# A change to a kernel

A Trainium2 kernel in raw Bass. Each change is traced through the code before it is run; then its result is given, and at the end why.

## The inputs

From the reference program:

~~~python
D_MODEL = 1024
BATCH = 1
SEQ = 1024
DEPTH = 1
CHUNK = 64
Q_BLOCK = 128
HEAD_DIM = 64
N_HEADS_FOX = 8
N_HEADS_DSA = 8
IDX_HEADS = 8
IDX_DIM = 64
TOPK_MAX = 256
ROPE_THETA = 10000.0
N_GROUPS = 4
EXPERTS_PER_GROUP = 8
N_EXPERTS = N_GROUPS * EXPERTS_PER_GROUP
TOP_K_INNER = 2
D_EXPERT = 512
EPS = 1e-6
W_FOX = N_HEADS_FOX * HEAD_DIM
W_DSA = N_HEADS_DSA * HEAD_DIM
IN_SPLITS = (W_FOX, W_FOX, W_FOX, N_HEADS_FOX,
             W_DSA, HEAD_DIM, HEAD_DIM,
             IDX_HEADS * IDX_DIM, IDX_DIM, IDX_HEADS,
             D_MODEL, D_MODEL)
IN_COLS = 3 * W_FOX + N_HEADS_FOX + W_DSA + 2 * HEAD_DIM + IDX_HEADS * IDX_DIM + IDX_DIM + IDX_HEADS + 2 * D_MODEL
POOL_WINDOWS = (2, 4, 8, 16)
POOL_GROUPS = len(POOL_WINDOWS)
POOL_WIDTH = D_MODEL // 2
POOL_GROUP_DIM = POOL_WIDTH // POOL_GROUPS
RNN_WIDTH = D_MODEL
RNN_HEADS = 16
RNN_HEAD_DIM = RNN_WIDTH // RNN_HEADS
RNN_CONV = 4
LRU_C = 8.0
D_FF = 3 * D_MODEL
FFN_CONV = 3
PLE_DIM = 256
N_BRANCH = 2
def setup_inputs(seed=0):
    out = dict(first_inputs(seed))
    for name, value in second_inputs(seed + 1).items():
        if name != "x":
            out[name + "_2"] = value
    return out
def setup_inputs(seed=0):
    import zlib
    import numpy as np
    out = dict(_drawn_inputs(seed))
    spreads = {}
    factors = {'norm1_g': 4.293,
     'b_gate': 8.0,
     'qn_fox': 8.0,
     'kn_fox': 8.0,
     'qn_dsa': 8.0,
     'kn_dsa': 8.0,
     'router_b_grp': 33.189,
     'router_b_exp': 30.842,
     'b_rg_gates_2': 21.748,
     'ffn_conv_b_2': 5.176,
     'g_ple_gate_2': 8.0,
     'g_ple_post_2': 3.818,
     'norm2_g': 3.838,
     'g_mix_pre_2': 2.877,
     'g_mix_post_2': 3.319,
     'pool_scale_2': 3.786,
     'g_ffn_post_2': 3.512}
    for name, (base, spread) in spreads.items():
        noise = np.random.default_rng([zlib.crc32(name.encode()), seed]).standard_normal(out[name].shape)
        drawn = base * np.exp(spread * noise) if base else spread * noise
        out[name] = __import__('jax').numpy.asarray(drawn.astype(out[name].dtype))
    for name, factor in factors.items():
        out[name] = (out[name] * factor).astype(out[name].dtype)
    return out
~~~

## The kernel

This version passes the check below. Parts that the changes do not touch are left out, as marked.

~~~python
from contextlib import ExitStack
import numpy as np
import concourse.bass as bass
from concourse import mybir
F32 = mybir.dt.float32
F32R = mybir.dt.float32r
BF16 = mybir.dt.bfloat16
I32 = mybir.dt.int32
ACT = mybir.ActivationFunctionType
ALU = mybir.AluOpType
AX = mybir.AxisListType
ds = bass.ds
# ... lines 13 to 16 left out
NB = T // P
# ... lines 18 to 21 left out
EPS = 1e-6
# ... lines 23 to 64 left out
for _t, _tile in enumerate(VECTORS):
# ... lines 66 to 83 left out
def program(nc, A, out):
    alloc = nc.alloc_sbuf_tensor_at
    sems, suffix = {}, ""
    def S(name):
        if name not in sems:
            sems[name] = nc.alloc_semaphore(name=name + suffix)
        return sems[name]
# ... lines 91 to 110 left out
    TT = alloc("TT", [P, 4, T], F32, offset=o_t)
# ... lines 112 to 126 left out
    eps = small("eps", [P, 1])
    bs = small("bs", [P, 10, 8])
    att = small("att", [P, 4, 4])
    gq = small("gq", [P, 13])
# ... lines 131 to 147 left out
    QKD = alloc("QKD", [P, 12, T], F32, offset=o_b)
# ... lines 149 to 155 left out
    SQ = alloc("SQ", [P, 2, T], F32, offset=o_b + 90112)
# ... lines 157 to 250 left out
    Y = nc.alloc_psum_tensor("Y", [P, T], F32)
# ... lines 252 to 303 left out
    def load(sp, n, r, src, k=KD, m=P, first=False, part=0):
# ... lines 305 to 307 left out
    def load_run(sp, n0, n, src_of, k=KD):
# ... lines 309 to 312 left out
        ch = chain(pool, "pool")
# ... lines 314 to 321 left out
        ch = chain(pool, "pool")
# ... lines 323 to 348 left out
    def ada_rows(dve, ch, total, rows, k, to=None):
# ... lines 350 to 360 left out
    def _(pool):
        ch = chain(pool, "pool")
        for t, v in ((one, 1.0), (eps, EPS), (ident, 0.0), (identb, 0.0), (causb, 0.0), (strict, 1.0), (onesb, 1.0),
# ... lines 364 to 370 left out
        ch(pool.affine_select(out=causb[:], in_=causb[:], compare_op=ALU.is_ge, fill=NEG, base=0,
                              pattern=[[-1, P]], channel_multiplier=1))
        ch(pool.affine_select(out=strict[:], in_=strict[:], compare_op=ALU.is_gt, fill=0.0, base=0,
                              pattern=[[1, P]], channel_multiplier=-1))
        pool.sem_inc(S("setup"), 1)
    @block.sync
    def _(sp):
# ... lines 378 to 381 left out
        for t, tile in enumerate(VECTORS):
# ... lines 383 to 401 left out
    def _(pe):
        pe.wait_ge(S("setup"), 1)
        pe.wait_ge(S("c_in"), 16)
        pe.transpose(Y[:, 0:KD], crow[0:KD, :], ident[0:KD, 0:KD]).then_inc(S("setup"), 1)
# ... lines 406 to 416 left out
        for t, n in enumerate(VROWS):
            last = pe.transpose(Y[:, HALF + t * P:HALF + t * P + n], vrows[0:n, t, :], ident[0:n, 0:n])
# ... lines 419 to 421 left out
        for b in range(NB):
            last = pe.matmul(Y[:, b * P:(b + 1) * P], rootb[:, b, :], ident[:], start=True, stop=True)
# ... lines 424 to 428 left out
    def _(act):
        ch = chain(act, "act")
        act.dma_start(crow[0:KD, :], flat(A["c"]).rearrange("(j p) -> j p", p=P)).then_inc(S("c_in"), 16)
        act.wait_ge(S("setup"), 2)
        ch(act.activation(cact[:, 0, :], Y[:, 0:KD], ACT.Sigmoid))
# ... lines 434 to 438 left out
        ch(act.activation(bs[:, 1, :], bs[:, 0, :], ACT.Ln, scale=1.0 / D, bias=eps[:]))
# ... lines 440 to 447 left out
    def _(dve):
        ch = chain(dve, "dve")
        dve.wait_ge(S("setup"), 3)
        ch(dve.tensor_tensor(cact[:, 1, :], cact[:, 0, :], Y[:, 0:KD], ALU.mult))
# ... lines 452 to 461 left out
        ch(dve.tensor_scalar(mean, total, 1.0 / D, EPS, ALU.mult, ALU.add))
# ... lines 463 to 469 left out
        for t, n in enumerate(VROWS):
            ch(dve.tensor_copy(VEC[:, t * P:t * P + n], Y[:, HALF + t * P:HALF + t * P + n]))
# ... lines 472 to 480 left out
    def mean_square(tag, src, tmp, wait, summed=0):
# ... lines 482 to 507 left out
    def add_mean(pe, squares, first, last, done):
        for h in range(2):
            ins = pe.matmul(Y[:, h * HALF:(h + 1) * HALF], meanD[:], squares[:, h * HALF:(h + 1) * HALF],
                            start=first, stop=last)
        ins.then_inc(S(done), 1)
    def root(act, tag, r, mean_done):
        ch = chain(act, "act")
        act.wait_ge(S(mean_done[0]), mean_done[1])
        ch(act.activation(r, Y[:], ACT.Ln, bias=eps[:]))
        ch(act.activation(r, r, ACT.Exp, scale=-0.5))
        act.sem_inc(S(tag + "_root"), 1)
    def newton_step(dve, ch, tag, r, t, to=None):
        dve.wait_ge(S(tag + "_root"), 1)
        ch(dve.scalar_tensor_tensor(t, r, -0.5, r, ALU.mult, ALU.mult))
        ch(dve.scalar_tensor_tensor(t, Y[:], EPS, t, ALU.add, ALU.mult))
# ... lines 523 to 538 left out
    def mean_half(pe, h, squares, first, last, done):
        pe.matmul(Y[:, tokens(h)], meanD[:], squares[:, tokens(h)], start=first, stop=last).then_inc(done, 1)
    def root_half(act, tag, r, h, mean, done="_mean"):
        ch = chain(act, "act")
        act.wait_ge(S(tag + done), mean)
        ch(act.activation(r[:, tokens(h)], Y[:, tokens(h)], ACT.Ln, bias=eps[:]))
        ch(act.activation(r[:, tokens(h)], r[:, tokens(h)], ACT.Exp, scale=-0.5))
        act.sem_inc(S(tag + "_root"), 1)
    def newton_half(dve, ch, tag, r, t, h):
        r, t, y = r[:, tokens(h)], t[:, tokens(h)], Y[:, tokens(h)]
        dve.wait_ge(S(tag + "_root"), h + 1)
        ch(dve.scalar_tensor_tensor(t, r, -0.5, r, ALU.mult, ALU.mult))
        ch(dve.scalar_tensor_tensor(t, y, EPS, t, ALU.add, ALU.mult))
# ... lines 552 to 565 left out
    def normed(tag, src, rstd, gain, shift, dh, dl, wait, keep=False):
# ... lines 567 to 576 left out
                else:
                    low_part = dve.scalar_tensor_tensor(dl[:, m, :], src[:, m, :], shift(m), dh[:, m, :].bitcast(F32),
                                                        ALU.add, ALU.subtract)
                low_part.then_inc(S(tag + "_lo"), 1)
            wait(dve)
            scale(0)
            scale(1)
            for m in range(KD):
                if m + 2 < KD:
                    scale(m + 2)
                low(m)
        @block.scalar
        def _(act):
            for m in range(KD):
                act.wait_ge(S(tag + "_scaled"), m + 1)
                if keep:
                    chain(act, "act")(act.activation(src[:, m, :], src[:, m, :], ACT.Identity, bias=shift(m)))
                if shift is None or keep:
                    high_part = act.activation(dh[:, m, :], src[:, m, :], ACT.Copy)
                else:
                    high_part = act.activation(dh[:, m, :], src[:, m, :], ACT.Identity, bias=shift(m))
                high_part.then_inc(S(tag + "_hi"), 1)
    @block.vector
    def _(dve):
        ch = chain(dve, "dve")
        def scale(m):
            ch(dve.scalar_tensor_tensor(scaled[:, m, :], C[:, m, :], gm[:, 0, m:m + 1], Y[:], ALU.mult, ALU.mult))
            dve.sem_inc(S("n1_scaled"), 1)
        dve.wait_ge(S("n1_spread"), 1)
        dve.wait_ge(S("xT_done"), KD)
        scale(0)
        scale(1)
        dve.wait_ge(S("ada_cols"), 2)
        ch(dve.tensor_tensor(MOD[:, 0:8], acc[0][:, 0:8], vec("ada_b", 0, 8), ALU.add))
        dve.sem_inc(S("n1_shift"), 1)
        for m in range(KD):
            if m + 2 < KD:
                scale(m + 2)
            dve.wait_ge(S("n1_hi"), m + 1)
            dve.scalar_tensor_tensor(Al[:, m, :], scaled[:, m, :], MOD[:, m:m + 1], Ah[:, m, :].bitcast(F32),
                                     ALU.add, ALU.subtract).then_inc(S("n1_lo"), 1)
    @block.scalar
    def _(act):
        act.wait_ge(S("n1_spread"), 1)
        act.wait_ge(S("n1_shift"), 1)
        for m in range(KD):
            act.wait_ge(S("n1_scaled"), m + 1)
            act.activation(Ah[:, m, :], scaled[:, m, :], ACT.Identity, bias=MOD[:, m:m + 1]).then_inc(S("n1_hi"), 1)
    def rotate(dve, ch, x, swapped, tmp):
        ch(dve.tensor_tensor(tmp, x, TT[:, 0, :], ALU.mult))
        ch(dve.tensor_tensor(swapped, swapped, TT[:, 1, :], ALU.mult))
        ch(dve.tensor_tensor(x, tmp, swapped, ALU.add))
    def swap_halves(act, dst, src, done):
        for q in range(4):
            act.dma_start(dst[32 * q:32 * q + 32, :], src[32 * (q ^ 1):32 * (q ^ 1) + 32, :]).then_inc(done, 16)
    BY_ACT = (4, 7)
    SEARCH = 32
    roped = [IQ[:, j, :] for j in range(4)] + [IK[:]]
    SCb = [SC[:, SCO[b]:SCO[b] + SCW[b]] for b in range(NB)]
    row = lambda t, j: t[:, ds(j, 1), :].rearrange("p a n -> p (a n)")
    half = lambda h: slice(HD * (h % 2), HD * (h % 2) + HD)
# ... lines 638 to 643 stand in the diff
    for _g, (_j, _b, _c, _w) in enumerate(dot_pairs):
        for _e in range(2):
            relus_of[(_j, _b, _e)] = 2 * _g + _e + 1
    unit_at = {u: i for i, u in enumerate(index_units)}
    DOTS_FROM = 4
    def dots_after(tile):
        first = max(0, 2 * (KD * tile - DOTS_FROM))
        return first, min(len(dot_pairs), 2 * (KD * (tile + 1) - DOTS_FROM))
    @block.sync
    def _(sp):
        for n in (2, 3):
            load(sp, n, n % 2, W1[:, :, C_IQ + n * P:C_IQ + (n + 1) * P])
        load(sp, 4, 0, W1[:, :, C_IK:C_IK + HD], m=HD)
        load(sp, 4, 0, W1[:, :, C_DK:C_DK + HD], m=HD, part=HD, first=True)
        load(sp, 5, 1, W1[:, :, C_DV:C_DV + HD], m=HD)
        load(sp, 5, 1, W1[:, :, C_IW:C_IW + 8], m=8, part=HD, first=True)
        load(sp, 5, 1, W1[:, :, C_FL:C_FL + 8], m=8, part=HD + 8, first=True)
        def gate_out(j):
            sp.wait_ge(S("gate_done"), j + 1)
            sp.dma_start(gates1[j * P:(j + 1) * P, :], TT[:, 2 + j % 2, :]).then_inc(S(f"gates1_st{j % 2}"), 16)
        for j in range(16):
            load(sp, G0 + j, j % 2, W1[:, :, C_G + j * P:C_G + (j + 1) * P])
            if j == 3:
                sp.wait_ge(S("k_norm"), 4)
                swap_halves(sp, E[:, 7, :], KX[:], S("k_swapped"))
            if j >= 4:
                gate_out(j - 4)
        for j in range(4):
            load(sp, V0 + j, j % 2, W1[:, :, C_FV + j * P:C_FV + (j + 1) * P])
            gate_out(12 + j)
            if j == 0:
                sp.wait_ge(S("nF_done"), 1)
                sp.dma_start(nFd, nF[:]).then_inc(S("nF_st"), 16)
        for j, tile in enumerate(Q_TILES):
            c0 = C_DQ + (tile - 8) * P if tile >= 8 else C_FQ + tile * P
            load(sp, Q0 + j, j % 2, W1[:, :, c0:c0 + P])
    @block.gpsimd
    def _(pool):
        pool.wait_ge(S("ada_sum"), 1)
        for n in range(2):
            split(pool, n, n, landed[n], first=True, hi=whi0, lo=wlo0)
        pool.wait_ge(S("n1_lo"), 6)
        for n in range(2, Q0 + 12):
            split(pool, n, n % 2, landed[n], m=HD + 16 if n == 5 else P, first=n < 4)
    @block.tensor
    def _(pe):
        def rows_of(src, m, turned):
            for b in range(NB):
                last = pe.transpose(Y[:, b * P:b * P + m], src[0:m, b * P:(b + 1) * P], ident[0:m, 0:m])
            last.then_inc(S(turned), 1)
        def mean_of(src, bank, done):
            for h in range(2):
                last = pe.matmul(bank[:, h * HALF:(h + 1) * HALF], meanH[:], src[:, h * HALF:(h + 1) * HALF],
                                 start=True, stop=True)
            last.then_inc(S(done), 1)
        def dots(g):
            j, b, c, w = dot_pairs[g]
            if g == 0:
                pe.wait_ge(S("v_rows"), 1)
            if g == 1:
                pe.wait_ge(S("k_norm"), 4)
            if g >= 2:
                pe.wait_ge(S(f"dots_free{g % 2}"), 2 * (g // 2))
            for e in range(2):
                last = pe.matmul(two_banks[g % 2][:, e * HALF:e * HALF + w], IQ[half(e), j, b * P:(b + 1) * P],
                                 IK[half(e), c:c + w], start=True, stop=True)
            last.then_inc(S("dots"), 1)
        def between(n, k):
            if n == G0 and k == 1:
                pe.wait_ge(S("v_cols"), 1)
                rows_of(E[:, 5, :], HD + 16, "v_turned")
            if G0 <= n < G0 + 3:
                i = KD * (n - G0) + k - DOTS_FROM
                if i == 0:
                    pe.wait_ge(S("roped"), 5)
                for g in (2 * i, 2 * i + 1):
                    if 0 <= g < len(dot_pairs):
                        dots(g)
            if n == G0 + 5 and k == 3:
                pe.wait_ge(S("lf_done"), 1)
                pe.wait_ge(S("dots_free0"), len(dot_pairs))
                for b in range(NB):
                    o = Y[0:NH, b * P:(b + 1) * P]
                    last = pe.matmul(o, FZ[:, 2, b, :], incl[:], start=True, stop=(b == 0))
                    if b:
                        last = pe.matmul(o, FZ[:, 5, b, :], meanD[:], start=False, stop=True)
                last.then_inc(S("nF_sum"), 1)
            if V0 < n <= V0 + 4 and k == 2:
                j = n - V0 - 1
                pe.wait_ge(S("v_cols"), j + 2)
                if j == 0:
                    pe.wait_ge(S("nF_done"), 1)
                else:
                    pe.wait_ge(S("v_rows"), j + 1)
                rows_of(E[:, 4 + j % 2, :], P, "v_turned")
            if Q0 < n and k == 3:
                q_mean(n - Q0 - 1)
        def q_mean(j):
            pe.wait_ge(S("q_sq"), j + 1)
            if j == 0:
                pe.wait_ge(S("v_rows"), 5)
# ... lines 745 to 752 stand in the diff
        for j in range(KD):
            pe.wait_ge(S("n1_lo"), j + 1)
            for r in range(2):
                for h in range(2):
                    o, cols = acc[r][:, tokens(h)], tokens(h)
                    pe.matmul(o, whi0[:, r, j, :], Ah[:, j, cols], start=(j == 0), stop=False)
                    pe.matmul(o, whi0[:, r, j, :], Al[:, j, cols], start=False, stop=False)
                    last = pe.matmul(o, wlo0[:, r, j, :], Ah[:, j, cols], start=False, stop=(j == KD - 1))
                if j == KD - 1:
                    last.then_inc(w_used, 1)
        for n in range(2, Q0 + 12):
            product(pe, n, n % 2, Ah, Al, free=take(n % 2),
                    m=HD + 16 if n == 5 else P, after=lambda k, n=n: between(n, k))
            if n == 5:
                pe.wait_ge(S("k_norm"), 1)
                mean_of(SQ[:, 0, :], XX, "k_norm")
        q_mean(11)
    @block.scalar
    def _(act):
        ch = chain(act, "act")
        def out_of(n, *parts):
            act.wait_ge(w_used, n + 1)
            for dst, src, func, kw in parts:
                ch(act.activation(dst, src, func, **kw))
            act.sem_inc(acc_free[n % 2], 1)
        copy = lambda dst, src: (dst, src, ACT.Copy, {})
        for j in range(4):
            if j == 2:
                act.wait_ge(S("angles"), 1)
                ch(act.activation(trig[:, 3, :], trig[:, 1, :], ACT.Sin))
                ch(act.activation(TT[:, 0, :], trig[:, 2, :], ACT.Sin))
                act.sem_inc(S("angles"), 1)
                act.preload_act_table_set("natural_log_exp_and_others")
            out_of(j, copy(IQ[:, j, :], acc[j % 2][:]))
            if j >= 2:
                act.wait_ge(S("roped"), j - 1)
            swap_halves(act, E[:, 2 * (j % 2), :], IQ[:, j, :], S(f"swapped{j % 2}"))
        out_of(4, copy(IK[0:HD, :], acc[0][0:HD, :]), copy(KX[HD:P, :], acc[0][HD:P, :]))
        act.dma_start(KX[0:HD, :], KX[HD:P, :]).then_inc(S("k_both"), 16)
        act.wait_ge(S("roped"), 3)
        for q in range(4):
            act.dma_start(E[32 * q:32 * q + 32, 0, :], IK[32 * (q % 2 ^ 1):32 * (q % 2 ^ 1) + 32, :])\
               .then_inc(S("swapped0"), 16)
        act.dma_start(IK[HD:P, :], IK[0:HD, :]).then_inc(S("swapped0"), 16)
        act.wait_ge(S("k_both"), 16)
        ch(act.activation(SQ[:, 0, :], KX[:], ACT.Square))
        act.sem_inc(S("k_norm"), 1)
        out_of(5, copy(E[0:HD + 16, 5, :], acc[1][0:HD + 16, :]))
        act.sem_inc(S("v_cols"), 1)
        act.wait_ge(S("v_turned"), 1)
        rows = Y[:].rearrange("p (b n) -> p b n", b=NB)
        ch(act.activation(FZ[:, 0, :, :], rows[:, :, HD + 8:HD + 16], ACT.Copy))
        act.sem_inc(S("forget"), 1)
        ch(act.activation(IW[:], rows[:, :, HD:HD + 8], ACT.Copy))
        ch(act.activation(DV[:], rows[:, :, 0:HD], ACT.Copy))
        act.sem_inc(S("v_rows"), 1)
        act.wait_ge(S("k_norm"), 2)
        ch(act.activation(SQ[:, 1, :], XX[:], ACT.Ln, bias=eps[:]))
        ch(act.activation(SQ[:, 1, :], SQ[:, 1, :], ACT.Exp, scale=-0.5))
        act.sem_inc(S("k_norm"), 1)
        act.wait_ge(S("forget"), 2)
        ch(act.activation(FZ[:, 1, :, :], FZ[:, 1, :, :], ACT.Exp, scale=-1.0))
        ch(act.activation(FZ[:, 2, :, :], FZ[:, 1, :, :], ACT.Ln, bias=1.0))
        act.sem_inc(S("forget"), 1)
        act.preload_act_table(ACT.Sigmoid)
        def relus(first, last):
            for g in range(first, last):
                j, b, c, w = dot_pairs[g]
                act.wait_ge(S("dots"), g + 1)
                for e in range(2):
                    u = unit_at[(j, b, e)]
                    if u >= 4:
                        act.wait_ge(S("index_sum"), u - 3)
                    ch(act.activation(E[:, u % 4, c:c + w], two_banks[g % 2][:, e * HALF:e * HALF + w], ACT.Relu))
                    act.sem_inc(S(f"dots_free{g % 2}"), 1)
                    act.sem_inc(S("relu"), 1)
        def gate(j):
            act.wait_ge(w_used, G0 + j + 1)
            if j >= 2:
                act.wait_ge(S(f"gates1_st{j % 2}"), 16 * (j // 2))
            ch(act.activation(TT[:, 2 + j % 2, :], acc[j % 2][:], ACT.Sigmoid, bias=vec("b_gate", j)))
            act.sem_inc(acc_free[j % 2], 1)
            act.sem_inc(S("gate_done"), 1)
        def count_above(i):
            act.wait_ge(S("mid"), i + 1)
            for b in BY_ACT:
                ch(act.activation(junk_act[:, 0:SCW[b]], SCb[b], ACT.Sign, bias=bs[:, 2, b - 2:b - 1],
                                  scale=-1.0, accum_out=bs[:, 3, b - 2:b - 1]))
            act.sem_inc(S("signs"), 1)
        def v_rows(j):
            act.wait_ge(S("v_turned"), j + 2)
            ch(act.activation(V[:, :, j * P:(j + 1) * P], rows, ACT.Copy))
            act.sem_inc(S("v_rows"), 1)
        for j in range(3):
            relus(*dots_after(j))
            gate(j)
        for j in range(3, 16):
            count_above(2 * j - 6)
            if j == 6:
                act.wait_ge(S("nF_sum"), 1)
                ch(act.activation(nF[:], Y[0:NH, :], ACT.Copy, scale=-1.0 / SCALE))
                act.sem_inc(S("nF_done"), 1)
            count_above(2 * j - 5)
            gate(j)
        for j in range(4):
            for i in range(2):
                if 26 + 2 * j + i < SEARCH:
                    count_above(26 + 2 * j + i)
                if j and i == 0:
                    v_rows(j - 1)
            out_of(V0 + j, copy(E[:, 4 + j % 2, :], acc[j % 2][:]))
            act.sem_inc(S("v_cols"), 1)
        act.preload_act_table_set("natural_log_exp_and_others")
        v_rows(3)
        for r in range(2):
            act.wait_ge(S(f"gates1_st{r}"), 16 * 8)
        def q_out(j):
            if j >= 2:
                act.wait_ge(S("q_normed"), j - 1)
            if Q_TILES[j] == 6:
                act.wait_ge(S("q_roped"), 4)
            if Q_TILES[j] == 0:
                act.wait_ge(S("searched"), 2)
                act.wait_ge(S("nF_st"), 16)
            out_of(Q0 + j, copy(QKD[:, Q_TILES[j], :], acc[j % 2][:]), (SQ[:, j % 2, :], acc[j % 2][:], ACT.Square, {}))
            act.sem_inc(S("q_sq"), 1)
# ... lines 879 to 885 stand in the diff
            act.wait_ge(S("q_normed"), j + 1)
            if j:
                act.wait_ge(S("q_roped"), j)
            swap_halves(act, E[:, 6, :], QKD[:, 8 + j, :], S("q_swapped"))
        for j in range(12):
            q_out(j)
            if 1 <= j <= 4:
                q_swap(j - 1)
            q_root(j)
    @block.vector
    def _(dve):
        ch = chain(dve, "dve")
        dve.wait_ge(S("pos_in"), 16)
        dve.wait_ge(S("x0T_st"), 16)
        a, n, u = trig[:, 0, :], trig[:, 1, :], trig[:, 2, :]
        ch(dve.tensor_copy(u, posi[:]))
        ch(dve.tensor_scalar(a, u, vec("freq"), None, ALU.mult))
        ch(dve.tensor_scalar(n, a, 1.0 / TWO_PI, ROUND, ALU.mult, ALU.add))
        ch(dve.tensor_scalar(n, n, ROUND, None, ALU.subtract))
        for part in split_two_pi():
            ch(dve.scalar_tensor_tensor(a, n, -part, a, ALU.mult, ALU.add))
        ch(dve.tensor_scalar(u, a, float(np.float32(np.pi / 2)), -TWO_PI, ALU.is_gt, ALU.mult))
        ch(dve.scalar_tensor_tensor(u, a, float(np.pi / 2), u, ALU.add, ALU.add))
        ch(dve.tensor_scalar(n, a, PI_IN, -PI_IN, ALU.min, ALU.max))
        ch(dve.tensor_scalar(u, u, PI_IN, -PI_IN, ALU.min, ALU.max))
        dve.sem_inc(S("angles"), 1)
        dve.wait_ge(S("angles"), 2)
        ch(dve.tensor_scalar(TT[:, 1, :], trig[:, 3, :], vec("freq", 1), None, ALU.mult))
        for j in range(13):
            src = "qn_fox" if j < 4 else "kn_fox" if j < 8 else "qn_dsa" if j < 12 else "kn_dsa"
            ch(dve.tensor_copy(gq[:, j:j + 1], vec(src)))
        for j in range(5):
            dve.wait_ge(S(f"swapped{j % 2}"), 64 * (j // 2 + 1) + (16 if j == 4 else 0))
            rotate(dve, ch, roped[j], E[:, 2 * (j % 2), :], E[:, 1, :])
            dve.sem_inc(S("roped"), 1)
        z, e, l, t, fz, before = (FZ[:, k, :, :] for k in (0, 1, 2, 3, 4, 5))
        dve.wait_ge(S("forget"), 1)
        ch(dve.tensor_tensor(z, z, fb[:].unsqueeze(1).broadcast_to([P, NB, NH]), ALU.add))
        ch(dve.scalar_tensor_tensor(e, z, -1.0, z, ALU.mult, ALU.max))
        dve.sem_inc(S("forget"), 1)
        def normalise(x, gain, r, t, mean):
            ch(dve.scalar_tensor_tensor(t, r, -0.5, r, ALU.mult, ALU.mult))
            ch(dve.scalar_tensor_tensor(t, mean, EPS, t, ALU.add, ALU.mult))
            ch(dve.scalar_tensor_tensor(r, t, 1.5, r, ALU.add, ALU.mult))
            ch(dve.scalar_tensor_tensor(x, x, gain, r, ALU.mult, ALU.mult))
        dve.wait_ge(S("k_norm"), 3)
        normalise(KX[:], gq[:, 12:13], SQ[:, 1, :], SQ[:, 0, :], XX[:])
        dve.sem_inc(S("k_norm"), 1)
        dve.wait_ge(S("forget"), 3)
        ch(dve.tensor_tensor(incl[:], strict[:], ident[:], ALU.add))
        ch(dve.tensor_scalar(t, e, 1.0, 1.0, ALU.add, ALU.subtract))
        ch(dve.tensor_scalar(t, t, 1e-30, None, ALU.max))
        ch(dve.reciprocal(t, t))
        ch(dve.tensor_tensor(t, t, e, ALU.mult))
        ch(dve.tensor_scalar(t, t, 2.0, None, ALU.min))
        ch(dve.tensor_tensor(l, l, t, ALU.mult))
        ch(dve.scalar_tensor_tensor(l, z, 0.0, l, ALU.min, ALU.subtract))
        ch(dve.tensor_scalar(fz, l, float(D), None, ALU.mult))
        ch(dve.tensor_copy(before[:, 1, :], fz[:, 0, :]))
        for b in range(2, NB):
            ch(dve.tensor_tensor(before[:, b, :], before[:, b - 1, :], fz[:, b - 1, :], ALU.add))
        dve.sem_inc(S("lf_done"), 1)
        lo, goal, half_mid, above_hi = (X[1][:, 8 * k:8 * k + 6] for k in range(4))
        low, high, mid, cnt, need, hi, few, many = (bs[:, k, 0:6] for k in range(8))
        dve.wait_ge(S("v_rows"), 1)
        for i, (j, b, h) in enumerate(index_units):
            dve.wait_ge(S("relu"), relus_of[(j, b, h)])
            e, w = E[:, i % 4, 0:SCW[b]], IW[:, b, 2 * j + h:2 * j + h + 1]
            if j == 0 and h == 0:
                ch(dve.tensor_scalar(SCb[b], e, w, None, ALU.mult))
            else:
                ch(dve.scalar_tensor_tensor(SCb[b], e, w, SCb[b], ALU.mult, ALU.add))
            dve.sem_inc(S("index_sum"), 1)
            if i == 9:
                dve.wait_ge(S("k_swapped"), 64)
                rotate(dve, ch, KX[:], E[:, 7, :], SQ[:, 0, :])
            if j == 3 and h == 1:
                c = slice(b - 2, b - 1)
                ch(dve.tensor_reduce(low[:, c], SCb[b], AX.X, ALU.min))
                ch(dve.tensor_reduce(high[:, c], SCb[b], AX.X, ALU.max))
                ch(dve.memset(SC[0:HD, SCO[b] + b * P + HD:SCO[b] + (b + 1) * P], NEG))
        for b in range(2, NB):
            ch(dve.memset(goal[:, b - 2:b - 1], float(SCW[b] - (2 * TOPK if b in BY_ACT else TOPK))))
        ch(dve.scalar_tensor_tensor(cnt, high, -1.0, high, ALU.mult, ALU.max))
        ch(dve.scalar_tensor_tensor(high, cnt, 2.0 ** -20, high, ALU.mult, ALU.add))
        ch(dve.tensor_scalar(hi, high, 1e-30, 0.5, ALU.add, ALU.mult))
        ch(dve.tensor_scalar(lo, low, 0.5, None, ALU.mult))
        for i in range(SEARCH):
            ch(dve.tensor_tensor(mid, lo, hi, ALU.add))
            dve.sem_inc(S("mid"), 1)
            ch.count(dve.tensor_scalar(half_mid, mid, 0.5, None, ALU.mult))
            for b in range(2, NB):
                if b not in BY_ACT:
                    ch(dve.tensor_scalar(junk[:, 0:SCW[b]], SCb[b], mid[:, b - 2:b - 1], None, ALU.is_lt, ALU.add,
                                         accum_out=cnt[:, b - 2:b - 1]))
            dve.wait_ge(S("signs"), i + 1)
            ch.count(dve.tensor_tensor(few, cnt, goal, ALU.is_le))
            ch(dve.tensor_tensor(many, cnt, goal, ALU.is_gt))
            ch.count(dve.scalar_tensor_tensor(above_hi, few, FAR, half_mid, ALU.mult, ALU.add))
            ch(dve.scalar_tensor_tensor(many, many, -FAR, half_mid, ALU.mult, ALU.add))
            ch.count(dve.tensor_tensor(hi, hi, above_hi, ALU.min))
            ch(dve.tensor_tensor(lo, lo, many, ALU.max))
        ch(dve.tensor_scalar(high, hi, 2.0, None, ALU.mult))
        ch(dve.tensor_scalar(low, lo, 2.0, None, ALU.mult))
        dve.sem_inc(S("searched"), 1)
        def mask(b):
            w, c = SCW[b], slice(b - 2, b - 1)
            above, tied, rank = E[:, 0, 0:w], E[:, 1, 0:w], E[:, 3, 0:w]
            ch(dve.tensor_scalar(above, SCb[b], high[:, c], None, ALU.is_gt, ALU.add, accum_out=cnt[:, c]))
            ch(dve.tensor_scalar(need[:, c], cnt[:, c], -1.0, float(TOPK), ALU.mult, ALU.add))
            ch(dve.scalar_tensor_tensor(tied, SCb[b], low[:, c], above, ALU.is_ge, ALU.subtract))
            ch(dve.tensor_tensor_scan(rank, tied, above, 0.0, ALU.add, ALU.bypass))
            ch(dve.scalar_tensor_tensor(tied, rank, need[:, c], tied, ALU.is_le, ALU.mult))
            ch(dve.tensor_tensor(above, above, tied, ALU.add))
            ch(dve.tensor_scalar(SCb[b], above, 1.0, -NEG, ALU.subtract, ALU.mult))
        for b in range(2):
            ch(dve.memset(SCb[b], 0.0))
            ch(dve.memset(SC[0:HD, SCO[b] + b * P + HD:SCO[b] + (b + 1) * P], NEG))
        for b in range(2, NB):
            mask(b)
        dve.sem_inc(S("searched"), 1)
        def q_rope(j):
# ... lines 1008 to 1014 stand in the diff
            if 1 <= j <= 4:
                q_rope(j - 1)
    units = [(kind, j, b) for kind in ("fox", "dsa") for j in range(4) for b in range(NB)]
    groups = [[(c, min(4, b + 1 - c)) for c in range(0, b + 1, 4)] for _, _, b in units for _ in range(2)]
    g0 = [sum(len(g) for g in groups[:s]) for s in range(2 * len(units) + 1)]
    nmax, psum = (lambda s: att[:, 0, s % 4:s % 4 + 1]), (lambda s: att[:, 1, s % 4:s % 4 + 1])
    rinv = lambda s: att[:, 2, s % 4:s % 4 + 1]
    @block.sync
    def _(sp):
        sp.wait_ge(S("nF_st"), 16)
        sp.wait_ge(w_used, N0["qkd"] + 12)
        def forget_sums(j):
            if j >= 2:
                sp.wait_ge(S("s_max"), 2 * NB * (j - 1))
# ... lines 1029 to 1034 stand in the diff
            if n in (2, 10):
                forget_sums(2 + n // KD)
            if n >= 2:
                sp.wait_ge(S("ada_used"), 2 * KD + n - 1)
            ada_load(sp, TT[:, n % 2, :], 2 + n // KD, n % KD, S("ada2_land%d" % (n % 2)))
    @block.tensor
# ... lines 1041 to 1046 stand in the diff
            for c in range(0, SCW[b], HALF):
                w = min(HALF, SCW[b] - c)
                diagonal = c + w == SCW[b]
                for e in range(2):
                    last = pe.matmul(acc[e][:, c:c + w], q[half(e), b * P:(b + 1) * P], k[half(e), c:c + w],
                                     start=True, stop=not (diagonal and kind == "fox"))
                    if diagonal and kind == "dsa":
                        last.then_inc(S("s_ps"), 1)
            if kind == "fox":
                for e in range(2):
                    pe.matmul(acc[e][:, b * P:(b + 1) * P], identb[:], causb[:], start=False, stop=True)\
                      .then_inc(S("s_ps"), 1)
        def turn(u):
            for s in (2 * u, 2 * u + 1):
                pe.wait_ge(S("p_ready"), s + 1)
                for i, (c, n) in enumerate(groups[s]):
                    g = g0[s] + i
                    if g >= 2:
                        pe.wait_ge(S("pt_ready"), g - 1)
                    for m in range(c, c + n):
                        last = pe.transpose(X[g % 2][:, (m - c) * P:(m - c + 1) * P], Pb[s % 6][:, m * P:(m + 1) * P],
                                            ident[:])
                    last.then_inc(S("p_turned"), 1)
# ... lines 1070 to 1075 stand in the diff
            if b == 0 and 0 <= q < 4:
                pe.wait_ge(S("o_out"), 2 * pair)
                ada_columns(pe, TT[:, 2 + q % 2, :], Y[:, HALF:HALF + KD], q + 3)
            if b == 4 and 0 <= q < 4:
                pe.wait_ge(S("mod_out"), q + 1)
            pe.wait_ge(S("pt_ready"), g0[2 * u + 2])
            for k in range(b + 1):
                for e in range(2):
                    h = 2 * j + e
                    v = V[:, k, h * HD:(h + 1) * HD] if kind == "fox" else DV[:, k, :]
# ... lines 1086 to 1092 stand in the diff
            if u + 2 < len(units):
                scores(u + 2)
            turn(u)
            if u:
                values(u - 1)
        values(len(units) - 1)
    @block.vector
    def _(dve):
        ch = chain(dve, "dve")
        def biased(s):
            kind, j, b = units[s // 2]
# ... lines 1104 to 1110 stand in the diff
            ch(dve.tensor_tensor_reduce(Pb[s % 6][:, 0:w], acc[s % 2][:, 0:w], bias, -SCALE, 3e38, ALU.add, ALU.min,
                                        nmax(s)))
            dve.sem_inc(acc_free[s % 2], 1)
            dve.sem_inc(S("s_max"), 1)
        def scaled(s):
            dve.wait_ge(S("exps"), s + 1)
            ch(dve.reciprocal(rinv(s), psum(s)))
            w = SCW[units[s // 2][2]]
            dve.tensor_scalar(Pb[s % 6][:, 0:w], Pb[s % 6][:, 0:w], rinv(s), None, ALU.mult).then_inc(S("p_ready"), 1)
        def ada(n):
            q, k = n // KD, n % KD
            if 0 <= q < 4:
                dve.wait_ge(S("ada2_land%d" % (n % 2)), 16 * (n // 2 + 1))
                ada_rows(dve, ch, TT[:, 2 + q % 2, :], TT[:, n % 2, :], k)
                if k == KD - 1:
                    dve.sem_inc(S("ada_sum"), 1)
            q -= 1
            if k == 3 and 0 <= q < 4:
                dve.wait_ge(S("ada_cols"), q + 3)
                c = 16 + KD * q
                ch(dve.tensor_tensor(MOD[:, c:c + KD], Y[:, HALF:HALF + KD], vec("ada_b", c, KD), ALU.add))
# ... lines 1132 to 1137 stand in the diff
            if u + 1 < len(units):
                biased(2 * u + 2)
# ... lines 1140 to 1145 stand in the diff
        ch = chain(act, "act")
        def exps(s):
            w = SCW[units[s // 2][2]]
            act.wait_ge(S("s_max"), s + 1)
# ... lines 1150 to 1155 stand in the diff
                g = g0[s] + i
                act.wait_ge(S("p_turned"), g + 1)
                act.activation(PT[s % 4][:, c:c + n, :], X[g % 2][:, 0:n * P].rearrange("p (a b) -> p a b", b=P),
                               ACT.Copy).then_inc(S("pt_ready"), 1)
        def out_of_bank(u):
            kind, j, b = units[u]
            act.wait_ge(S("pv"), u + 1)
# ... lines 1163 to 1169 stand in the diff
            if u + 1 < len(units):
                exps(2 * u + 2)
                exps(2 * u + 3)
            turned(2 * u)
            turned(2 * u + 1)
            if u and units[u - 1][2] % 4 == 3:
                out_of_bank(u - 1)
        out_of_bank(len(units) - 1)
        act.wait_ge(S("o_out"), 16)
        for j in range(8):
            src = OF if j < 4 else OD
            act.activation(Ah[:, j, :], src[:, j % 4, :], ACT.Copy).then_inc(S("o_hi"), 1)
    @block.vector
    def _(dve):
        ch = chain(dve, "dve")
        for j in range(8):
            dve.wait_ge(S("o_hi"), 8 if j == 4 else j + 1)
            src = OF if j < 4 else OD
            ch(dve.tensor_tensor(Al[:, j, :], src[:, j % 4, :], Ah[:, j, :].bitcast(F32), ALU.subtract))
            dve.sem_inc(S("o_lo"), 1)
    @block.sync
    def _(sp):
        def weights(m):
            n = 2 * m + N0["proj"]
            load(sp, n, 0, WPF[:, :, ds(m * P, P)], k=4)
            load(sp, n + 1, 1, WPD[:, :, ds(m * P, P)], k=4)
        def gate_pair(m, r):
            for g in range(2):
                sp.dma_start(TT[:, 2 * r + g, :], gates1[ds(m * P + g * D, P), :]).then_inc(S(f"gate_in{r}"), 16)
        for m in range(2):
            weights(m)
        sp.wait_ge(S("o_lo"), 8)
        for m in range(2):
            gate_pair(m, m)
        with sp.Fori(1, 4) as i:
            for r in range(2):
                weights(2 * i + r)
                sp.wait_ge(S("merged"), 2 * i + r - 1)
                gate_pair(2 * i + r, r)
        sp.dma_start(C[:], tiles(x0T)).then_inc(S("x0T_in"), 16)
        def x1_out(m):
            sp.wait_ge(S("x1_done"), m + 1)
            if m:
                sp.wait_ge(S("x1T_st"), 16 * m)
            sp.dma_start(x1T[m * P:(m + 1) * P, :], C[:, m, :]).then_inc(S("x1T_st"), 16)
        for m in range(KD):
            load(sp, N0["wout"] + m, m % 2, WOUT[:, :, m * P:(m + 1) * P])
            if m == 2:
                sp.wait_ge(S("merged"), 8)
                sp.dma_start(rw[:, :, 0:N_GRP], A["router_w_grp"][0].rearrange("(k p) n -> p k n", p=P)).then_inc(S("rt_in"), 16)
                sp.dma_start(rw[:, :, N_GRP:], A["router_w_exp"][0].rearrange("(k p) n -> p k n", p=P)).then_inc(S("rt_in"), 16)
                sp.dma_start(rbias[:, 0:N_GRP], A["router_b_grp"].broadcast_to([P, N_GRP])).then_inc(S("rt_in"), 16)
                sp.dma_start(rbias[:, N_GRP:], A["router_b_exp"].broadcast_to([P, N_EXP])).then_inc(S("rt_in"), 16)
            if m >= 3:
                x1_out(m - 3)
        for m in range(KD - 3, KD):
            x1_out(m)
            if m == KD - 2:
                sp.wait_ge(w_used, N0["wout"] + 8)
                sp.dma_start(rI[:], A["from_end"].broadcast_to([P, N_EXP])).then_inc(S("rt2_in"), 16)
                sp.dma_start(rTk[:], A["result_row"]).then_inc(S("rt2_in"), 16)
# ... lines 1231 to 1238 left out
    def route(pe, j):
        pe.wait_ge(S("n2_lo"), j + 1)
        for h in range(2):
            o, cols = Y[0:LOGITS, h * HALF:(h + 1) * HALF], slice(h * HALF, (h + 1) * HALF)
# ... lines 1243 to 1275 left out
        ch = chain(dve, "dve")
# ... lines 1277 to 1318 left out
        ch = chain(act, "act")
# ... lines 1320 to 1344 left out
    def _(pe):
# ... lines 1346 to 1364 left out
        for b in range(NB + 1):
            o = Y[:, HALF + b * N_EXP:HALF + (b + 1) * N_EXP]
# ... lines 1367 to 1379 left out
    def _(act):
        ch = chain(act, "act")
        act.wait_ge(S("logits"), 1)
        ch(act.activation(rLT[:], Y[0:LOGITS, :], ACT.Copy))
        act.sem_inc(S("logits"), 1)
        act.wait_ge(S("n2_mean"), 1)
        ch(act.activation(root2, X[1][:, 0:NB], ACT.Ln, bias=eps[:]))
        ch(act.activation(root2, root2, ACT.Exp, scale=-0.5))
# ... lines 1388 to 1396 left out
    def _(dve):
        ch = chain(dve, "dve")
# ... lines 1399 to 1406 left out
        ch(dve.scalar_tensor_tensor(root2_t, X[1][:, 0:NB], EPS, root2_t, ALU.add, ALU.mult))
# ... lines 1408 to 1446 left out
        number, taken_by, after, before = (rNt[:, k, :] for k in range(4))
        ch(dve.tensor_copy(number, Y[:, HALF + NB * N_EXP:HALF + (NB + 1) * N_EXP]))
# ... lines 1449 to 1463 left out
        ch(dve.tensor_tensor(rK[:], Y[:, HALF:HALF + NB * N_EXP].rearrange("p (b n) -> p b n", b=NB),
                             every(before, N_EXP), ALU.add))
        pos, slot = rS[:, 10:12, :], rS[:, 12:14, :]
        for k, o in enumerate((rO1, rO2)):
# ... lines 1468 to 1582 left out
    def _(pe):
# ... lines 1584 to 1599 left out
        def turn_hidden(s):
            pe.wait_ge(S("hidden"), s + 1)
            for j in range(4):
                last = pe.transpose(Y[:, j * P:(j + 1) * P], Hm[:, j * P:(j + 1) * P], ident[:])
# ... lines 1604 to 1630 left out
    def _(act):
# ... lines 1632 to 1652 left out
        def slot(s, first=False, last=False):
# ... lines 1654 to 1664 left out
            act.activation(HTh[:], Y[:, 0:HALF].rearrange("p (m n) -> p m n", m=4), ACT.Copy).then_inc(S("h_hi"), 1)
# ... lines 1666 to 1683 left out
    def _(dve):
# ... lines 1685 to 1709 left out
        def slot(s, first=False, last=False):
# ... lines 1711 to 1724 left out
            dve.tensor_tensor(HTl[:], Y[:, 0:HALF].rearrange("p (m n) -> p m n", m=4), HTh[:].bitcast(F32),
# ... lines 1726 to 1741 left out
        ch = chain(dve, "dve")
# ... lines 1743 to 1761 left out
    turn_banks = (X[0], X[1], Y[:, 0:HALF], Y[:, HALF:])
# ... lines 1763 to 1789 left out
        ch = chain(pool, "pool")
# ... lines 1791 to 1837 left out
        ch = chain(act, "act")
# ... lines 1839 to 1859 left out
        ch = chain(dve, "dve")
# ... lines 1861 to 1885 left out
    def _(pe):
        product_run(pe, N0["rx"], 8, Ah, Al)
        with pe.Fori(0, 8) as j:
# ... lines 1889 to 1892 left out
            for g in range(2):
                for h in range(2):
                    o = Y[:, h * HALF:(h + 1) * HALF] if g == 0 else X[h][:]
# ... lines 1896 to 1903 left out
        def pooled_product(g):
# ... lines 1905 to 1907 left out
            for h in range(2):
                o = (Y, XX)[g % 2][:, h * HALF:(h + 1) * HALF]
# ... lines 1910 to 1921 left out
    def _(act):
        ch = chain(act, "act")
        act.wait_ge(S("lru_abs"), 1)
        ch(act.activation(sp8[:, 1, :], sp8[:, 0, :], ACT.Exp, scale=-1.0))
        ch(act.activation(sp8[:, 2, :], sp8[:, 1, :], ACT.Ln, bias=1.0))
# ... lines 1927 to 1937 left out
        def tile(j, last):
# ... lines 1939 to 1942 left out
            ch.count(act.activation(RZ, Y[:], ACT.Sigmoid, bias=vecd("b_rg_gates_2", j)))
            for h in range(2):
                (ch if h else ch.count)(act.activation(IN_[:, h * HALF:(h + 1) * HALF], X[h][:], ACT.Sigmoid, bias=vecd("b_rg_gates_2", j + 8)))
# ... lines 1946 to 1950 left out
            ch(act.activation(LG, IN_, ACT.Ln, bias=1.0))
            ch(act.activation(IN_, IN_, ACT.Ln, scale=2.0))
# ... lines 1953 to 1956 left out
            act.sem_inc(S("mult"), 1)
# ... lines 1958 to 1975 left out
    def _(dve):
        ch = chain(dve, "dve")
# ... lines 1978 to 1985 left out
        def pooled_unit(i):
# ... lines 1987 to 1989 left out
            step = i - (0, 3, 7, 12)[g]
            s = TT[:, g % 2, :]
            if step == 0:
                dve.wait_ge(S("u_out"), g + 1)
                ch(dve.tensor_tensor(UP[:, g, :], UP[:, g, :], R3, ALU.mult))
            elif step <= g + 1:
                widen(g, 2 ** (step - 1), (step - 1) % 2)
# ... lines 1997 to 2066 left out
        def pooled_out(g):
# ... lines 2068 to 2070 left out
            ch(dve.tensor_scalar(TT[:, 2, :], (Y, XX)[g % 2][:], vec("pool_scale_2", g), None, ALU.mult))
# ... lines 2072 to 2121 left out
        ch = chain(pool, "pool")
# ... lines 2123 to 2163 left out
        product_half(pe, 0, 1, Ah, Al, w_used, after=mean4)
# ... lines 2165 to 2168 left out
        ch = chain(dve, "dve")
# ... lines 2170 to 2186 left out
        ch = chain(act, "act")
# ... lines 2188 to 2196 left out
        ch = chain(act, "act")
# ... lines 2198 to 2249 left out
        ch = chain(dve, "dve")
# ... lines 2251 to 2301 left out
    p_banks = (XX, Y)
# ... lines 2303 to 2474 left out
        ch = chain(act, "act")
# ... lines 2476 to 2524 left out
        ch = chain(dve, "dve")
# ... lines 2526 to 2620 left out
~~~

## The check

Each version is built for the chip and then run in the instruction-level simulator with its race detector on. The run must end, and the outputs must be finite and agree with the reference within bounds. A version can fail by a data race, a semaphore race, a deadlock, NaN or inf, wrong values, a read of memory that it has not written, or a refusal by the build. The simulator fills memory that was never written with NaN and refuses most reads of bytes that still belong to an earlier tile.

## Change 1, to the kernel above

~~~diff
--- before.py
+++ after.py
@@ -638,6 +638,7 @@
     G0, V0, Q0 = N0["gates"], N0["fv"], N0["qkd"]
     Q_TILES = (8, 9, 10, 11, 0, 4, 1, 5, 2, 6, 3, 7)
     two_banks = (Y, XX)
+    q_bank = lambda j: Y if j == 11 else two_banks[j % 2]
     index_units = [(j, b, e) for j in range(4) for b in range(2, NB) for e in range(2)]
     dot_pairs = [(j, b, c, min(HALF, SCW[b] - c)) for j in range(4) for b in range(2, NB) for c in range(0, SCW[b], HALF)]
     relus_of = {}
@@ -745,8 +746,8 @@
             if j == 1:
                 pe.wait_ge(S("searched"), 1)
             if j >= 2:
-                pe.wait_ge(S("q_normed"), j - 1)
-            mean_of(SQ[:, j % 2, :], two_banks[j % 2], "q_mean")
+                pe.wait_ge(S("q_normed"), 11 if j == 11 else j - 1)
+            mean_of(SQ[:, j % 2, :], q_bank(j), "q_mean")
         for r in range(2):
             pe.wait_ge(w_lo, r + 1)
             pe.wait_ge(acc_free[r], take(r))
@@ -879,7 +880,7 @@
         def q_root(j):
             act.wait_ge(S("q_mean"), j + 1)
             r = TT[:, 2 + j % 2, :]
-            ch(act.activation(r, two_banks[j % 2][:], ACT.Ln, bias=eps[:]))
+            ch(act.activation(r, q_bank(j)[:], ACT.Ln, bias=eps[:]))
             ch(act.activation(r, r, ACT.Exp, scale=-0.5))
             act.sem_inc(S("q_root"), 1)
         def q_swap(j):
@@ -1008,7 +1009,7 @@
             dve.wait_ge(S("q_swapped"), 64 * j + 64)
             rotate(dve, ch, QKD[:, 8 + j, :], E[:, 6, :], E[:, 7, :])
             dve.sem_inc(S("q_roped"), 1)
-        for j, tile in enumerate(Q_TILES):
+        for j, tile in enumerate(Q_TILES[:11]):
             dve.wait_ge(S("q_root"), j + 1)
             normalise(QKD[:, tile, :], gq[:, tile:tile + 1], TT[:, 2 + j % 2, :], SQ[:, j % 2, :], two_banks[j % 2][:])
             dve.sem_inc(S("q_normed"), 1)
@@ -1029,6 +1030,7 @@
             for h in (2 * j, 2 * j + 1):
                 sp.dma_start(nFb[h % 4][:], nFd[h:h + 1, :].broadcast_to([P, T])).then_inc(S("nF_in"), 16)
         forget_sums(0)
+        sp.wait_ge(S("s_max"), 1)
         forget_sums(1)
         sp.wait_ge(S("q_roped"), 4)
         for n in range(4 * KD):
@@ -1041,6 +1043,8 @@
     def _(pe):
         def scores(u):
             kind, j, b = units[u]
+            if u == 3 * NB:
+                pe.wait_ge(S("q_normed"), 14)
             for e in range(2):
                 pe.wait_ge(acc_free[e], take(e))
             q, k = (QKD[:, j, :], QKD[:, 4 + j, :]) if kind == "fox" else (QKD[:, 8 + j, :], KX[:])
@@ -1070,6 +1074,8 @@
         def values(u):
             kind, j, b = units[u]
             pair = u // NB
+            if u == 0:
+                pe.wait_ge(S("q_normed"), 12)
             if pair and b % 4 == 0:
                 pe.wait_ge(S("o_out"), 2 * (pair - 1) + b // 4 + 1)
             q = pair - 2
@@ -1086,7 +1092,7 @@
                     last = pe.matmul(Y[half(e), b * P:(b + 1) * P], v, PT[(2 * u + e) % 4][:, k, :],
                                      start=(k == 0), stop=(k == b))
             last.then_inc(S("pv"), 1)
-        pe.wait_ge(S("q_normed"), 12)
+        pe.wait_ge(S("q_normed"), 11)
         scores(0)
         scores(1)
         for u in range(len(units)):
@@ -1104,7 +1110,9 @@
             w = SCW[b]
             dve.wait_ge(S("s_ps"), s + 1)
             if kind == "fox" and b == 0:
-                dve.wait_ge(S("nF_in"), 16 * max(2 * j + 2, 4))
+                dve.wait_ge(S("nF_in"), 16 * (2 * j + 2))
+            if s == NB:
+                dve.wait_ge(S("nF_in"), 64)
             if s >= 6:
                 dve.wait_ge(S("p_turned"), g0[s - 5])
             bias = nFb[(2 * j + s % 2) % 4][:, 0:w] if kind == "fox" else SCb[b]
@@ -1132,6 +1140,17 @@
                 dve.sem_inc(S("mod_out"), 1)
                 if q == 3:
                     ch(dve.scalar_tensor_tensor(gm[:, 1, :], MOD[:, 32:40], 1.0, vec("norm2_g", 0, 8), ALU.add, ALU.mult))
+        def last_key(step):
+            x, r, t = QKD[:, Q_TILES[11], :], TT[:, 3, :], SQ[:, 1, :]
+            if step == 0:
+                dve.wait_ge(S("q_root"), 12)
+                ch(dve.scalar_tensor_tensor(t, r, -0.5, r, ALU.mult, ALU.mult))
+                ch(dve.scalar_tensor_tensor(t, Y[:], EPS, t, ALU.add, ALU.mult))
+            if step == 1:
+                ch(dve.scalar_tensor_tensor(r, t, 1.5, r, ALU.add, ALU.mult))
+            if step == 2:
+                ch(dve.scalar_tensor_tensor(x, x, gq[:, Q_TILES[11]:Q_TILES[11] + 1], r, ALU.mult, ALU.mult))
+            dve.sem_inc(S("q_normed"), 1)
         biased(0)
         biased(1)
         for u in range(len(units)):
@@ -1140,6 +1159,8 @@
                 biased(2 * u + 3)
             scaled(2 * u)
             scaled(2 * u + 1)
+            if u < 3:
+                last_key(u)
             ada(u - NB)
     @block.scalar
     def _(act):
@@ -1150,6 +1171,8 @@
             act.activation(Pb[s % 6][:, 0:w], Pb[s % 6][:, 0:w], ACT.Exp, bias=nmax(s), scale=-1.0,
                            accum_out=psum(s)).then_inc(S("exps"), 1)
         def turned(s):
+            if s == 3:
+                act.wait_ge(S("q_normed"), 13)
             if s >= 4:
                 act.wait_ge(S("pv"), s // 2 - 1)
             for i, (c, n) in enumerate(groups[s]):
@@ -1163,7 +1186,7 @@
             cols = slice((b - 3) * P, (b + 1) * P)
             dst = OF if kind == "fox" else OD
             act.activation(dst[:, j, cols], Y[:, cols], ACT.Copy).then_inc(S("o_out"), 1)
-        act.wait_ge(S("q_normed"), 12)
+        act.wait_ge(S("q_normed"), 11)
         exps(0)
         exps(1)
         for u in range(len(units)):
~~~

### Trace

1. The diff, in order.
 - `q_bank`: Y for j=11, else `two_banks[j % 2]`.
 - `q_mean`: wait 11 instead of 10 for j=11; bank Y.
 - `q_root`: reads `q_bank(j)`.
 - DVE loop: `Q_TILES[:11]`, so eleven `q_normed` increments.
 - Sync: `s_max` >= 1 between `forget_sums(0)` and `(1)`.
 - `scores`: at u=24, `q_normed` >= 14. `values`: at u=0, >= 12. PE entry wait: 12 to 11.
 - `biased`: `nF_in` wait becomes 16*(2j+2), plus 64 at s=8.
 - `last_key`: three steps on QKD tile 7, TT 3, SQ 1 and Y, each incrementing `q_normed`.
 - ACT: `turned(3)` waits 13; entry wait 12 to 11.

2. Mean of tile 11 in Y. Tile 10 also uses Y. Could PE overwrite Y while DVE still reads tile 10's mean? `pe.wait_ge(S("q_normed"), 11 if j == 11 else j - 1)` requires the eleventh increment, which follows `normalise` of j=10, the last reader of Y. ACT's Ln of j=10 precedes `q_root` 11, which that normalise awaited. The matmuls use `start=True, stop=True`, one per 512-column half, so each stays in a 2 KiB bank. No read overlaps.

3. Can this new wait hang? Eleven needs `q_root` 11, which needs `q_mean(10)`. That call is made from `between` at n=Q0+11, k=3, ahead of the final `q_mean(11)` on PE. ACT runs `q_root(10)` before `q_out(11)`, and `q_out(11)` supplies `q_sq` 12 after waiting only for `q_normed` 10. The chain advances.

4. Inputs of the deferred normalisation. The original arguments for j=11 are x=QKD tile 7, gain `gq[:, 7:8]`, r=TT slot 3, t=SQ slot 1, mean=XX. `last_key` uses the same with Y for the mean: step 0 forms -0.5*r*r and then (mean+EPS)*t, step 1 (t+1.5)*r, step 2 x*gain*r. All four instructions of `normalise` appear in order. `dve.wait_ge(S("q_root"), 12)` covers ACT's writes of r, QKD 7 and SQ 1, and through `q_mean` 12 the PE read of SQ 1. Arithmetic is unchanged, and only one operand is in PSUM.

5. Y between step 0 and attention. `values(0)` is the first attention writer of Y and waits `q_normed` 12, incremented after step 0's Y read. ACT's Ln read of Y precedes `q_root` 12, so it is covered too. `ada_columns` on Y starts with pair 2, u=16. Could transposes collide instead? `turn(0)` writes X, the XX banks, whose last reader is tile 9's normalise (`q_normed` 10, below the entry wait of 11). That is why moving the mean to Y is needed, and it is consistent.

6. Same-engine hazards on DVE. Are t and r read stale across steps separated by `biased` and `scaled`? Each instruction goes through `ch`, and the increments follow with the same form `normalise` and its `sem_inc` use. The Trainium skill warns that DVE read-after-write needs a semaphore; `ch` stands around every writer here, while `ch.count` is not used.

7. Who else writes t, r or x meanwhile? TT slot 3 is next written by `ada_rows` into `TT[:, 2 + q % 2, :]` with q=1, at u=16, on DVE. The sync queue loads only TT 0 and 1. The layout lines for PT, Pb and nFb are left out. SQ 1 evidently conflicts with a PT slot: `turned(3)` waits 13, after step 1, t's last read. That wait sits before any of `turned(3)`'s activations into `PT[3]`. `turned(0..2)` run without it, so PT slots 0 to 2 would have to lie elsewhere; no printed line contradicts this, and SQ 0 is free after `q_normed` 11. Pb 0 to 5 are also written by u=1 (`biased(4)`, `biased(5)`); no printed line puts them on SQ. Not decidable further.

8. Tile 7's first use. `kind == "fox"`, j=3 uses `QKD[:, 4 + j, :]`=7, first at u=24=3*NB, with the wait for 14 ahead of the matmuls. Pairs 0 to 2 use tiles 0..2 and 4..6, normalised by j=9 in `Q_TILES` (8,9,10,11,0,4,1,5,2,6). Query tile 3 is j=10, covered by 11. The dsa tiles 8..11 are j=0..3, with rope done in DVE order before the loop's end (j=4), hence before 11.

9. The `nF_in` rework. `forget_sums(0)` yields 32 and `biased(0)` waits 32. Could increments from `forget_sums(1)` meet that wait early? They are issued only after `s_max` 1, incremented by DVE after `biased(0)` has passed. `biased(1)` waits 32 again, but DVE has already seen 32. The next value, 64, is awaited at s=8. `forget_sums(2)` waits `s_max` 16, after s=15, so its increments cannot stand in for the 64. At s=16, 17 the wait is 64, already met. For j=2 (96, at s=32): `forget_sums(3)` comes at n=10 after the wait for `ada_used` of n=9, that is eight uses, the last by `ada(7)` at u=15, after `biased(32)` and `(33)`. At s=48 the wait is 128. Buffers: `nFb[2]`, `nFb[3]` are first read at s=16. Counts are unambiguous.

10. Deadlock across the start of attention. SP delivers 32 after `w_used` and `nF_st`. PE scores(0) runs, DVE `biased(0)`, `(1)`. PE scores(1). DVE u=0: biased 2, 3; ACT exps 0, 1; scaled 0, 1; last_key 0 gives 12. PE u=0: scores(2) needs biased 2, 3, then turn(0). ACT u=0: exps 2, 3, turned 0, 1. DVE u=1: biased 4, 5, scaled 2, 3, last_key 1 gives 13. ACT u=1: exps 4, 5, turned 2, then turned 3 with 13. PE u=1: scores(3), turn(1) with `pt_ready` 1 and 2, values(0) with 12 and `pt_ready` 4. DVE u=2: biased 6 needs `p_turned` 1, biased 7 needs 2; last_key 2 gives 14. Nothing in steps 0 or 1 needs values(0) or turned(3). No cycle.

11. Lowered entry waits. PE's first scores also wait `acc_free`, which covers ACT's `q_out(11)` reads of acc. ACT's exps wait `s_max`, and the DVE order keeps Pb writes after all normalisations except tile 11's. For that one the risk is only the hidden aliasing of step 7.

12. Weighing: arithmetic, Y and counts close. The riskiest access is the late use of SQ 1 as scratch against `PT[3]`, closed by `if s == 3: act.wait_ge(S("q_normed"), 13)`; the remaining doubt is the unprinted layout. The forecast is that it passes.

Verdict before the run: it passes the check (chance of passing: 82 in 100).

### Result

The version passed the check. It also gave the right result on a Trainium2 chip.

## Why change 1 passed

A near version failed with a semaphore race:

~~~text
SemaphoreRace: DVE (I-7713) waits for semaphore $181 nF_in >= 64, which can be met by SP (I-5497) (incremented it to 48), SP (I-5498) (incremented it to 64) and also by SP (I-5503) (incremented it to 80), SP (I-5504) (incremented it to 96): on hardware the wait may pass after either.
~~~

From that version to this one:

~~~diff
--- before.py
+++ after.py
@@ -1112,4 +1112,6 @@
             if kind == "fox" and b == 0:
                 dve.wait_ge(S("nF_in"), 16 * (2 * j + 2))
+            if s == NB:
+                dve.wait_ge(S("nF_in"), 64)
             if s >= 6:
                 dve.wait_ge(S("p_turned"), g0[s - 5])
~~~

The place most easily broken is the shared count `nF_in`. Each `forget_sums` call adds 32 to it, and the change replaces the old `16 * max(2 * j + 2, 4)`, which made DVE observe 64 at s=0, by `16 * (2 * j + 2)`.

The rule behind the message, for a `wait_ge` on a cumulative DMA semaphore that is not already satisfied: an increment that the wait does not count must be ordered after that wait, or after the increments that the wait counts. At s=0 the wait is for 32. The new `sp.wait_ge(S("s_max"), 1)` holds `forget_sums(1)` back until `biased(0)` has passed it.

For 64, `forget_sums(2)` waits only for `s_max` 16, which DVE reaches at the end of `biased(15)`. In the near version DVE then waits for 64 at s=16, while those two transfers may already raise the count to 80 and 96. The message names this: 64 can be met by I-5497 and I-5498, or by I-5503 and I-5504. `16 * (2 * j + 2)` is 64 only for j=1, so the wait is one of those at s=16 and s=17.

`if s == NB:` makes DVE observe 64 at s=8. Since `s_max` 16 comes later on DVE, the transfers to 80 and 96 cannot precede that wait, and the waits at s=16 and 17 are already satisfied. In the old kernel the 64 seen at s=0 did this work.

The trace in hindsight. The forecast was right. Step 9 decided it: it ordered the 64 at s=8 before `s_max` 16, and so before `forget_sums(2)`.

Step 10 is false in "values(0) with 12 and `pt_ready` 4": the wait is `g0[2 * u + 2]`, and for u=0 `g0[2]` is 2, one group for each of s=0 and s=1. The absence of a cycle does not depend on it. Step 3 is false in "after waiting only for `q_normed` 10": `q_out(11)` calls `out_of`, which also waits for `w_used` at Q0+12, but that counts products which PE runs before its final `q_mean(11)`, so the chain still advances.

Step 7 guessed from the new wait in `turned(3)`, with the layout lines left out, that `SQ` slot 1 shares memory with `PT[3]`, and step 5 rested on X being the `XX` banks. The pass settles that no race was found there in the simulator; the chip run gave the right result. Step 12 named the guessed alias as riskiest, where the near run points to `nF_in`.

To carry over. When a change lowers the early wait on a cumulative DMA semaphore, check for each threshold that the waiting engine has observed it before it makes the increment that releases the next transfers, or that those transfers are ordered after the increments that the threshold counts.
